# A change to a kernel

A Trainium2 kernel in raw Bass. Each change is traced through the code before it is run; then its result is given, and at the end why.

## The inputs

From the reference program:

~~~python
D_MODEL = 2048
BATCH = 1
SEQ = 512
DEPTH = 1
DEC_BATCH = 8
DEC_SEQ = 4
PAST_LEN = 4096
PAGE_SIZE = 128
HEAD_DIM = 128
N_META = 16
H_ATT = D_MODEL // 256
H_CONV = D_MODEL // 512
H_MLSTM = D_MODEL // 512
D_ATT = H_ATT * HEAD_DIM
D_CONV = H_CONV * HEAD_DIM
D_MLSTM = H_MLSTM * HEAD_DIM
D_MIX = D_ATT + D_CONV + D_MLSTM
CONV_WIDTH = 3
D_FF = 4 * D_MODEL
Q_BLOCK = 128
CHUNK = 128
D_IN = 3 * D_ATT + 3 * D_CONV + 4 * D_MLSTM + 2 * H_MLSTM
ALPHA = (2 * DEPTH) ** 0.25
BETA_INIT = (8 * DEPTH) ** -0.25
SB_SCALE = HEAD_DIM ** -0.5
SB_BIAS_INIT = -6.0
MLSTM_K_SCALE = HEAD_DIM ** -0.5
LN_EPS = 1e-5
RMS_EPS = 1e-6
kernel_name = 'hymba_sb_conv_mlstm_step'
_drawn_inputs = setup_inputs
def setup_inputs(seed: int = 0) -> dict:
    key = jax.random.key(seed)
    ks = jax.random.split(key, 23)
    f32 = jnp.float32
    n_pages = PAST_LEN // PAGE_SIZE
    n_phys = (DEC_BATCH * n_pages * 5) // 4
    def nrm(k, shape, scale=1.0):
        return jax.random.normal(k, shape, f32) * scale
    page_table = jax.random.permutation(ks[4], n_phys)[: DEC_BATCH * n_pages]
    page_table = page_table.reshape(DEC_BATCH, n_pages).astype(jnp.int32)
    return {
        'x_prompt': nrm(ks[0], (BATCH, SEQ, D_MODEL)),
        'x_sample': nrm(ks[1], (DEC_BATCH, DEC_SEQ, D_MODEL)),
        'cache_k': nrm(ks[2], (DEPTH, n_phys, PAGE_SIZE, H_ATT, HEAD_DIM)),
        'cache_v': nrm(ks[3], (DEPTH, n_phys, PAGE_SIZE, H_ATT, HEAD_DIM)),
        'page_table': page_table,
        'state_conv': nrm(ks[5], (DEPTH, DEC_BATCH, CONV_WIDTH - 1, D_CONV)),
        'state_C': nrm(ks[6], (DEPTH, DEC_BATCH, H_MLSTM, HEAD_DIM, HEAD_DIM), 0.1),
        'state_n': nrm(ks[7], (DEPTH, DEC_BATCH, H_MLSTM, HEAD_DIM), 0.1),
        'state_m': nrm(ks[8], (DEPTH, DEC_BATCH, H_MLSTM)),
        'meta_tokens': nrm(ks[9], (N_META, D_MODEL)),
        'w_in': nrm(ks[10], (DEPTH, D_MODEL, D_IN), D_MODEL ** -0.5),
        'sb_bias': SB_BIAS_INIT + nrm(ks[22], (DEPTH, H_ATT), 0.1),
        'conv_w': nrm(ks[11], (DEPTH, CONV_WIDTH, D_CONV), CONV_WIDTH ** -0.5),
        'b_i': nrm(ks[12], (DEPTH, H_MLSTM), 0.1),
        'b_f': 3.0 + nrm(ks[13], (DEPTH, H_MLSTM), 0.5),
        'g_mix': 1.0 + nrm(ks[14], (DEPTH, D_MIX), 0.05),
        'w_out': nrm(ks[15], (DEPTH, D_MIX, D_MODEL), BETA_INIT * D_MIX ** -0.5),
        'ln1_g': 1.0 + nrm(ks[16], (DEPTH, D_MODEL), 0.05),
        'ln1_b': nrm(ks[17], (DEPTH, D_MODEL), 0.02),
        'w_up': nrm(ks[18], (DEPTH, D_MODEL, D_FF), D_MODEL ** -0.5),
        'w_down': nrm(ks[19], (DEPTH, D_FF, D_MODEL), BETA_INIT * D_FF ** -0.5),
        'ln2_g': 1.0 + nrm(ks[20], (DEPTH, D_MODEL), 0.05),
        'ln2_b': nrm(ks[21], (DEPTH, D_MODEL), 0.02),
    }
def setup_inputs(seed=0):
    import zlib
    import numpy as np
    out = dict(_drawn_inputs(seed))
    spreads = {}
    factors = {'ln1_b': 2.687, 'ln2_b': 2.772}
    for name, (base, spread) in spreads.items():
        noise = np.random.default_rng([zlib.crc32(name.encode()), seed]).standard_normal(out[name].shape)
        drawn = base * np.exp(spread * noise) if base else spread * noise
        out[name] = __import__('jax').numpy.asarray(drawn.astype(out[name].dtype))
    for name, factor in factors.items():
        out[name] = (out[name] * factor).astype(out[name].dtype)
    return out
~~~

## The kernel

This version passes the check below. Parts that the changes do not touch are left out, as marked.

~~~python
from contextlib import ExitStack
import concourse.bass as bass
from concourse import mybir
F32 = mybir.dt.float32
F32R = mybir.dt.float32r
I32 = mybir.dt.int32
ALU = mybir.AluOpType
ACT = mybir.ActivationFunctionType
P = 128
D = 2048
KT = D // P
NMETA, SEQ = 16, 512
TP = NMETA + SEQ
NB, NQ = 8, 4
NS = NB * NQ
T = TP + NS
HALF = T // 2
NTT = 5
TAIL = T - 4 * P
TT = [(t * P, P if t < 4 else TAIL) for t in range(NTT)]
HA, HC, HM = 8, 4, 4
# ... lines 22 to 24 left out
SCALE = HD ** -0.5
# ... lines 26 to 32 left out
class Chain:
    def __init__(self, eng, sem, base=0):
        self.eng, self.sem, self.base, self.n = eng, sem, base, 0
    def __call__(self, ins):
        self.n += 1
        ins.then_inc(self.sem, 1)
# ... lines 39 to 47 left out
def load_keys(eng, dram, pages, b, s, slot):
    return [eng.dma_start(slot[32 * quarter:32 * (quarter + 1), :, :],
                          dram["cache_k"][0][page_of(eng, dram, pages, b * NPAGE + 8 * quarter + s)]
                          .rearrange("a (r i) h d -> i (a r) (h d)", i=32)) for quarter in range(4)]
# ... lines 52 to 55 left out
def phase_mix(nc, dram, keep):
    ident, ones, hT, qs, tn_dram = keep["ident"], keep["ones"], keep["hT"], keep["qs"], dram["tn_dram"]
    with ExitStack() as ctx:
# ... lines 59 to 72 left out
        left = sb("left", [P, T + 1])
# ... lines 74 to 79 left out
        bias8 = sb("bias8", [P, HA])
# ... lines 81 to 93 left out
        sext = sb("sext", [P, NB * (2 + NQ)])
# ... lines 95 to 113 left out
        consts, small_in, masks = sem("consts"), sem("small_in"), sem("masks")
# ... lines 115 to 118 left out
        (gate_ps, gate_act, gate_dve, cstate_ps, cnew_ps, cnew_done, cout_done, conv_done, conv_out, rowsel_done, rows_ps,
         rows_copied, c0_ps, c0_copied, sml_ps, w_done, qsc_done, num_ps, vwp_done, vws_done, cp_ps, cs_ps, head_done, e_arg,
         e_done, osig_done, kv_free, tn_done, m_out, c0_in, scratch_out, tn_out, bias_done, pages_in, keys_in) = (sem(x) for x in (
             "gate_ps gate_act gate_dve cstate_ps cnew_ps cnew_done cout_done conv_done conv_out rowsel_done rows_ps "
             "rows_copied c0_ps c0_copied sml_ps w_done qsc_done num_ps vwp_done vws_done cp_ps cs_ps head_done e_arg "
             "e_done osig_done kv_free tn_done m_out c0_in scratch_out tn_out bias_done pages_in keys_in").split())
# ... lines 125 to 131 left out
        def _(sp):
# ... lines 133 to 150 left out
            def load(u, parity, col):
                if isinstance(u, int) and u < 2:
# ... lines 153 to 187 left out
        def _(pe):
            mm, tr = nc.tensor.matmul, nc.tensor.transpose
            pe.wait_ge(consts, 2)
# ... lines 191 to 294 left out
            for c in range(HC):
                if c == 0:
                    pe.wait_ge(small_in, 16 * NSMALL)
# ... lines 298 to 331 left out
            def mlstm_head(m, last_head):
# ... lines 333 to 336 left out
                for n, base in enumerate((0, 32)):
                    for half in range(2):
                        mm(G[n][:, half, 0:HALF], ones[base:base + HM, :],
                           rowsel[base:base + HM, half * HALF:(half + 1) * HALF], start=True, stop=True)
                mm(B5[:, 0:NS], ones[64:64 + HM, :], rowsel[64:64 + HM, 0:NS], start=True, stop=True)\
# ... lines 342 to 346 left out
                def gather(n, k):
                    k0, kr = TT[k]
                    w = wml[n % 2]
                    for g, stat in ((0, kvn[0:kr, 0, k, :]), (1, ones[0:kr, :])):
# ... lines 351 to 380 left out
                mm(G[1][:, 1, NMETA:TAIL], ones[:, :], qsc[:, 1, :], start=False, stop=True)
                pe.wait_ge(c0_copied, m + 1)
                for b in range(NB):
                    last = mm(G[0][:, 1, NMETA + NQ * b:NMETA + NQ * (b + 1)], c0T[:, b, :],
                              qsc[:, 0, NQ * b:NQ * (b + 1)], start=False, stop=(b == NB - 1))
# ... lines 386 to 411 left out
        def _(ac):
            A = nc.scalar.activation
            step = Chain(ac, act)
            for n in range(XT):
# ... lines 416 to 418 left out
                A(xh[:, 4 * g:4 * g + 4, t0:t0 + r], (B4, B5, B6, B7)[g][:, 0:4 * r].rearrange("p (k r) -> p k r", k=4),
                  ACT.Copy).then_inc(xh_done, 1)
            def split(u, parity, uses, first=False):
                ac.wait_ge(raw_full[parity], uses)
                if not first:
                    ac.wait_ge(unit_done, u - 1)
                A(wh[parity][:, :, :], raw[parity][:, :, :], ACT.Copy).then_inc(hi_done, 1)
            def fills(parity, n):
                return 16 * (n + 1) if parity == 0 else 16 * n
            def evac(u, parity, out, scale=1.0, bank=None):
                ac.wait_ge(unit_done, u + 1)
                A(two(out), (G[parity] if bank is None else bank)[:, :, 0:HALF], ACT.Copy, scale=scale).then_inc(evac_done, 1)
# ... lines 431 to 433 left out
            A(two(prob[0][0:HM, :]), G[0][0:HM, :, 0:HALF], ACT.Copy).then_inc(gate_act, 1)
            A(two(prob[1][0:HM, :]), G[0][32:32 + HM, :, 0:HALF], ACT.Copy).then_inc(evac_done, 1)
# ... lines 436 to 443 left out
            A(rows[32:32 + HM, :], left[0:HM, 0:T], ACT.Exp, scale=-1.0)
            A(rows[64:64 + HM, 0:NS], prob[1][0:HM, 0:NS], ACT.Exp)
            A(small[0:HM, 64:64 + NB], prob[1][0:HM, NQ - 1:NS:NQ], ACT.Exp).then_inc(gate_act, 1)
            def kv_copy(n_before):
                ac.wait_ge(kvT_done, n_before + 1)
                A(kvn[:, 0, 0:4, :], B6[:, :].rearrange("p (t d) -> p t d", t=4), ACT.Copy)
                A(kvn[0:TAIL, :, 4, :], B7[0:TAIL, 0:2 * HD].rearrange("p (n d) -> p n d", n=2), ACT.Copy)\
                    .then_inc(kv_act, 1)
            def sigmoid(h, s, t, n):
# ... lines 453 to 457 left out
                ac.wait_ge(small_in, 16 * NSMALL)
                bias = bias_h[s][0:r, 0:1]
                if t == 4:
                    for half in range(2):
                        ins = A(prob[0][0:r, half * HALF:(half + 1) * HALF], S45[half][0:r, 0:HALF], ACT.Sigmoid,
                                bias=bias, scale=SCALE)
                else:
                    ins = A(prob[n % 2][0:r, 0:w], S45[(t + 1) % 2][0:r, 0:w], ACT.Sigmoid, bias=bias, scale=SCALE)
                ins.then_inc(p_done, 1)
            def copy_aT(h, t, n):
                r = TT[t][1]
                ac.wait_ge(aT_ps, 5 * h + n + 1)
                if t == 4:
                    A(attnT4[:, 0:4, :], B6[:, 0:4 * r].rearrange("p (k r) -> p k r", k=4), ACT.Copy)
                    A(attnT4[0:r, 4, :], B6[0:r, 4 * r:5 * r], ACT.Copy).then_inc(aT_done, 1)
                else:
                    A(attnT[:, t % 2, 0:t + 1, :], B6[:, 0:(t + 1) * P].rearrange("p (k r) -> p k r", k=t + 1),
                      ACT.Copy).then_inc(aT_done, 1)
            ac.wait_ge(small_in, 16 * NSMALL)
            with ac.Fori(0, HA // 2) as i:
                for s in range(2):
# ... lines 479 to 482 left out
                    A(bias_h[s][:, :], bias8[:, bass.ds(h, 1)], ACT.Copy).then_inc(bias_done, 1)
                    ac.wait_ge(kv_free, h + 1)
                    kv_copy(h)
                    A(qs[:, bass.ds(h, 1), :], prj[s][0][:, TP:T].rearrange("p (a n) -> p a n", a=1), ACT.Copy)
                    for j in range(3):
                        evac(u0 + j, (q + j) % 2, prj[1 - s][j])
                        if j == 0:
                            split(u0 + 2, q, fills(q, 3 * i + fill0 + 2))
                            ac.wait_ge(bias_done, h + 1)
# ... lines 492 to 503 left out
            for c in range(HC):
# ... lines 505 to 514 left out
                A(cout[:, :], B6[0:2 + 2 * NB, 0:HD], ACT.Copy).then_inc(cout_done, 1)
# ... lines 516 to 522 left out
            def mlstm_head(m, last_head):
                kv_copy(HA + m)
                ac.wait_ge(rows_ps, m + 1)
                A(two(prob[0][:, :]), G[0][:, :, 0:HALF], ACT.Copy)
                A(two(kept[:, :]), G[1][:, :, 0:HALF], ACT.Copy)
                A(sbc[:, :], B5[:, 0:NS], ACT.Copy).then_inc(rows_copied, 1)
# ... lines 529 to 544 left out
                for n, bank in enumerate((B6, B7)):
                    ins = A(c0T[:, 4 * n:4 * n + 4, :], bank[:, :].rearrange("p (b v) -> p b v", b=4), ACT.Copy)
                ins.then_inc(c0_copied, 1)
# ... lines 548 to 552 left out
                if not last_head:
# ... lines 554 to 557 left out
                    ml_split(m + 2, 0) if not (isinstance(m, int) and m == HM - 2) else None
# ... lines 559 to 570 left out
        def _(dv):
# ... lines 572 to 580 left out
            def split(u, parity):
                dv.wait_ge(hi_done, u + 1)
                V.tensor_tensor(wl[parity][:, :, :], raw[parity][:, :, :], wh[parity][:, :, :].bitcast(F32),
                                ALU.subtract).then_inc(lo_done, 1)
# ... lines 585 to 588 left out
            ig, f, cf, lf, x1, m_run = prob[0], prob[1], kept, attn[0], attn[1], left
            bi, bf, m0, seg_tmp = small[0:HM, 0:1], small[0:HM, 1:2], small[0:HM, 2:2 + NB], small[0:HM, 16:16 + NB]
            def seg(x, q=0):
                return x[0:HM, TP + q:T:NQ]
            g4 = slice(0, HM)
            dv.wait_ge(masks, 1)
            dv.wait_ge(small_in, 16 * NSMALL)
# ... lines 596 to 599 left out
            step(V.memset(left[g4, 0:T], 1.0))
            dv.wait_ge(gate_act, 2)
            step(V.scalar_tensor_tensor(lf[g4, :], f[g4, :], 0.0, x1[g4, :], ALU.min, ALU.subtract))
            step(V.memset(seg(left), 0.0))
            step(V.tensor_tensor_scan(cf[g4, :], left[g4, 0:T], lf[g4, :], 0.0, ALU.mult, ALU.add))
# ... lines 605 to 614 left out
            V.tensor_copy(small[g4, 80:80 + NB], seg(m_run, NQ - 1))
            step(V.tensor_tensor(rows[g4, :], cf[g4, :], m_run[g4, 0:T], ALU.subtract))
            for q in range(NQ):
                ins = V.tensor_tensor(f[g4, q:NS:NQ], seg(rows, q), m0, ALU.add)
            ins.then_inc(gate_dve, 1)
# ... lines 620 to 623 left out
            step(V.memset(left[:, 0:1], 1.0))
# ... lines 625 to 628 left out
            def stick(h, t, n):
# ... lines 630 to 639 left out
                step(V.tensor_tensor_scan(left[0:r, 1:w + 1], newest_first, newest_first, 1.0, ALU.mult, ALU.bypass))
                if t == 4:
                    V.tensor_copy(tn[:, bass.ds(h, 1)], left[0:r, T:T + 1]).then_inc(tn_done, 1)
                if n >= 2:
                    dv.wait_ge(aT_ps, 5 * h + n - 1)
                V.tensor_tensor(a[:, 0:w], p[:, 0:w], left[0:r, 0:w][:, ::-1], ALU.mult).then_inc(a_done, 1)
# ... lines 646 to 674 left out
            for c in range(HC):
# ... lines 676 to 683 left out
                step(V.tensor_tensor(us[:, :, 2:2 + NQ], cc[:, TP:T].rearrange("p (b q) -> p b q", b=NB),
# ... lines 685 to 688 left out
                V.tensor_copy(cnew[:, 2:2 + 2 * NB].rearrange("p (b j) -> p b j", b=NB), us[:, :, NQ:NQ + 2])\
# ... lines 690 to 692 left out
                for j in range(3):
                    w = convw[:, c, j:j + 1]
                    if j == 0:
                        V.tensor_scalar(y[:, 0:TP], uext[:, 0:TP], w, None, ALU.mult)
                        step(V.tensor_scalar(ys, us[:, :, 0:NQ], w, None, ALU.mult))
                    else:
                        V.scalar_tensor_tensor(y[:, 0:TP], uext[:, j:j + TP], w, y[:, 0:TP], ALU.mult, ALU.add)
                        step(V.scalar_tensor_tensor(ys, us[:, :, j:j + NQ], w, ys, ALU.mult, ALU.add))
# ... lines 701 to 706 left out
            def mlstm_head(m, last_head):
# ... lines 708 to 714 left out
                for q in range(NQ):
                    ins = V.tensor_tensor(qsc[:, 1, q:NS:NQ], qsc[:, 0, q:NS:NQ],
                                          n0T[:, bass.ds(m, 1), :].rearrange("p a b -> p (a b)"), ALU.mult)
                ins.then_inc(qsc_done, 1)
# ... lines 719 to 730 left out
                for n, k in enumerate(ML_ORDER):
# ... lines 732 to 734 left out
                    if k == 4:
                        step(V.tensor_tensor(w[0:kr, 512:T], w[0:kr, 512:T], mask_tail_le[:, :], ALU.mult))
                        V.tensor_copy(ecol[0:kr, 4, 0:1], w[0:kr, TP - 1:TP])
                        step(V.tensor_copy(ecol[0:kr, 4, 1:1 + NB], w[0:kr, TP + NQ - 1:T:NQ]))
# ... lines 739 to 742 left out
                    if k == 4:
                        ins = V.tensor_tensor(w[0:kr, 512:T], w[0:kr, 512:T], B5[0:kr, 0:TAIL], ALU.mult)
                    else:
                        V.tensor_tensor(w[:, k0:512], w[:, k0:512], B4[:, k0:512], ALU.mult)
                        ins = V.tensor_tensor(w[:, 512:TP], w[:, 512:TP], B5[:, 0:NMETA], ALU.mult)
                    ins.then_inc(w_done, 1)
# ... lines 749 to 753 left out
                for k in range(NTT):
                    kr = NMETA if k == 4 else P
                    ins = V.tensor_scalar(vw[0:kr, k, :], kvn[0:kr, 0, k, :], ecol[0:kr, k, 0:1], None, ALU.mult)
                ins.then_inc(vwp_done, 1)
# ... lines 758 to 770 left out
                for b in range(NB):
                    ins = V.tensor_scalar(vw[0:TAIL, b, :], kvn[0:TAIL, 0, 4, :], ecol[0:TAIL, 4, 1 + b:2 + b], None, ALU.mult)
                ins.then_inc(vws_done, 1)
                if not last_head and not (isinstance(m, int) and m == HM - 2):
# ... lines 775 to 781 left out
                for b in range(NB):
                    last = NQ * b + NQ - 1
                    ins = V.scalar_tensor_tensor(c0[:, b, :], c0[:, b, :], sbc[:, last:last + 1],
                                                 G[0][:, b // 4, b % 4 * P:(b % 4 + 1) * P], ALU.mult, ALU.add)
                ins.then_inc(head_done, 1)
# ... lines 787 to 798 left out
        def _(po):
            G_ = nc.gpsimd
            step = Chain(po, pool)
            def select(ap, op, base, pattern, fill):
                return G_.affine_select(out=ap, in_=ap, compare_op=op, fill=fill, base=base, pattern=pattern,
                                        channel_multiplier=1)
            step(G_.memset(ident[:, :], 0.0))
            select(ident[:, :], ALU.not_equal, 0, [[-1, P]], 1.0).then_inc(consts, 1)
            G_.memset(ones[:, :], 1.0).then_inc(consts, 1)
            po.dma_start(small[0:HM, 0:1], dram["b_i"][0].rearrange("(m a) -> m a", a=1)).then_inc(small_in, 16)
            po.dma_start(small[0:HM, 1:2], dram["b_f"][0].rearrange("(m a) -> m a", a=1)).then_inc(small_in, 16)
            with nc.allow_non_contiguous_dma("a few hundred words"):
                po.dma_start(small[0:HM, 2:2 + NB], dram["state_m"][0].rearrange("b m -> m b")).then_inc(small_in, 16)
                for c in range(HC):
                    po.dma_start(convw[:, c, :], dram["conv_w"][0, :, c * P:(c + 1) * P].rearrange("j p -> p j"))\
                        .then_inc(small_in, 16)
            po.dma_start(cstate, dram["state_conv"][0].rearrange("b j d -> (b j) d")).then_inc(small_in, 16)
            po.dma_start(n0nat[:, :, :], dram["state_n"][0]).then_inc(small_in, 16)
            po.dma_start(bias8[:, :], every_partition(dram["sb_bias"], HA)).then_inc(small_in, 16)
            step(G_.memset(rows[:, :], 0.0))
            step(G_.memset(onehot3[:, :], 0.0))
            for base in (0, 32, 64):
                step(select(onehot3[:, :], ALU.not_equal, -base, [[-1, HM]], 1.0))
            step(G_.memset(mask_lt[:, :], 1.0))
            step(select(mask_lt[:, :], ALU.is_gt, 0, [[-1, P]], 0.0))
            step(G_.memset(mask_le[:, :], 1.0))
            step(G_.affine_select(out=mask_le[:, :], in_=mask_le[:, :], compare_op=ALU.is_ge, fill=0.0, base=0,
                                  pattern=[[1, P]], channel_multiplier=-1))
            same = mask_tail[:, 512:T].rearrange("p (g j) -> p g j", j=NQ)
            step(G_.memset(mask_tail[:, :], 1.0))
            step(select(same, ALU.is_ge, 0, [[-NQ, TAIL // NQ], [0, NQ]], 0.0))
            step(G_.affine_select(out=same, in_=same, compare_op=ALU.is_ge, fill=0.0, base=NQ - 1,
                                  pattern=[[NQ, TAIL // NQ], [0, NQ]], channel_multiplier=-1))
            step(G_.memset(mask_tail[0:NMETA, 512:TP], 1.0))
            step(G_.tensor_copy(mask_tail_le[:, :], mask_tail[:, 512:T]))
            step(G_.affine_select(out=mask_tail_le[:, :], in_=mask_tail_le[:, :], compare_op=ALU.is_ge, fill=0.0, base=0,
                                  pattern=[[1, TAIL]], channel_multiplier=-1))
            step(select(mask_tail[:, 512:T], ALU.is_gt, 0, [[-1, TAIL]], 0.0))
            step(G_.affine_select(out=mask_tail[:, 0:512], in_=mask_tail[:, 0:512], compare_op=ALU.is_ge, fill=0.0,
# ... lines 838 to 882 left out
def phase_decode(nc, dram, keep):
    ident, ones, hT, qs = keep["ident"], keep["ones"], keep["hT"], keep["qs"]
    NJ = HA // 2
    STEPS = 8
    NR = PAGE // 32
    ROW = HA * HD
    with ExitStack() as ctx:
        def sb(name, shape, dt=F32):
            return ctx.enter_context(nc.sbuf_tensor("dec_" + name, shape, dt))
        def sem(name):
            return ctx.enter_context(nc.semaphore("dec_" + name))
        def ps(name, shape):
            return ctx.enter_context(nc.psum_tensor("dec_" + name, shape, F32))
        k_nat = [first_keys(keep["raw"]), sb("k_nat1", [P, NR, ROW])]
        kT = [sb(f"kT{i}", [P, NR, HA, 4, 32]) for i in range(2)]
        v_nat = [sb(f"v_nat{i}", [P, 4, ROW]) for i in range(2)]
        qd = sb("qd", [P, NJ, 2, 4, 32])
        prob, kept = sb("prob", [P, 1024]), sb("kept", [P, 1024])
        left, a = sb("left", [P, 1025]), sb("a", [P, 1024])
        aT = sb("aT", [P, STEPS, NJ, 4, 2 * NQ])
        o_sb = sb("o_sb", [P, 2 * HD])
        pages, g_mix = keep["pages"], keep["g_mix"]
        raw, wh0, wl0 = keep["raw"], keep["wh0"], keep["wl0"]
        brow = sb("brow", [P, 1])
        tnrow = sb("tnrow", [1, NB, HA, NQ])
        mrow = sb("mrow", [1, NJ, 4, 2, NQ])
        bias8 = sb("bias8", [1, HA])
        bias_row = sb("bias_row", [1, NJ, 4, 2, NQ])
        mcol = sb("mcol", [P, 1])
        sq = [sb(f"sq{i}", [P, T]) for i in range(4)]
        sd, rs = sb("sd", [P, T]), sb("rs", [P, T])
        pick = sb("pick", [P, 63])
        spread = sb("spread", [P, KT, P])
        eps = sb("eps", [P, 1])
        R, R2 = ps("R", [P, 2, 512]), ps("R2", [P, 512])
        S = ps("S", [P, 2, 512])
        O = ps("O", [P, 512])
        X6, X7 = ps("X6", [P, 512]), ps("X7", [P, 512])
        k_in = [sem(f"k_in{i}") for i in range(2)]
# ... lines 922 to 932 stand in the diff
        def _(sp):
            sp.sem_inc(k_in[0], 64)
            def load_k(b, s):
                if not (isinstance(b, int) and b == 0 and s < 2):
                    sp.wait_ge(kt_done, 8 * b + s - 1)
                for load in load_keys(sp, dram, pages, b, s, k_nat[s % 2]):
                    load.then_inc(k_in[s % 2], 16)
            def load_v(b, s):
                if not (isinstance(b, int) and b == 0 and s < 2):
                    sp.wait_ge(av_done, 8 * b + s - 1)
                for quarter in range(4):
                    src = dram["cache_v"][0][page_of(sp, dram, pages, b * NPAGE + 8 * quarter + s)].rearrange("a t h d -> (a t) (h d)")
                    sp.dma_start(v_nat[s % 2][:, quarter, :], src).then_inc(v_in[s % 2], 16)
            load_k(0, 1)
            sp.dma_start(bias8[:, :], dram["sb_bias"]).then_inc(small_in, 16)
            with nc.allow_non_contiguous_dma("a vector of the width"):
                sp.dma_start(g_mix[:, :], dram["g_mix"][0].rearrange("(k p) -> p k", p=P)).then_inc(g_in, 16)
            with nc.allow_non_contiguous_dma("256 words"):
                for b in range(NB):
                    sp.dma_start(tnrow[:, b, :, :], dram["tn_dram"][NQ * b:NQ * (b + 1), :].rearrange("(a q) h -> a h q", a=1))\
                        .then_inc(small_in, 16)
            for s in range(2, STEPS):
                load_k(0, s)
            load_k(1, 0)
            load_v(0, 0)
            load_k(1, 1)
            load_v(0, 1)
            for s in range(2, STEPS):
                load_k(1, s)
                load_v(0, s)
            with sp.Fori(2, NB) as b:
                for s in range(STEPS):
                    load_k(b, s)
                    load_v(b - 1, s)
            for s in range(STEPS):
                load_v(NB - 1, s)
            sp.wait_ge(kt_done, 8 * NB)
            for u in range(2):
                sp.dma_start(raw[:, u, :, :], dram["w_out"][0][:, u * P:(u + 1) * P].rearrange("(k p) n -> p k n", p=P))\
                    .then_inc(w_in[u], 16)
            sp.wait_ge(w_in[1], 16)
        @block.gpsimd
# ... lines 975 to 993 stand in the diff
            G_.memset(pick[:, 31:32], 1.0).then_inc(norm_consts, 1)
            G_.affine_select(out=spread[:, :, :].rearrange("p (i j) c -> p i j c", j=4),
                             in_=spread[:, :, :].rearrange("p (i j) c -> p i j c", j=4), compare_op=ALU.not_equal, fill=1.0,
                             base=0, pattern=[[-1, 4], [-32, 4], [0, P]], channel_multiplier=1).then_inc(norm_consts, 1)
            with po.Fori(1, NB) as b:
                po.wait_ge(qk_done, 8 * b)
                queries(b)
        @block.vector
# ... lines 1002 to 1014 stand in the diff
                    dv.wait_ge(qk_done, 8 * b + s - 1)
                V.transpose(flat(kT[s % 2][:, :, :, :, :].rearrange("p r h b i -> p r (h b i)")), flat(k_nat[s % 2][:, :, :]))\
                    .then_inc(kt_done, 1)
            def stick(b):
                dv.wait_ge(p_done, b + 1)
                step(V.tensor_scalar(kept[:, :], prob[:, :], -1.0, 1.0, ALU.mult, ALU.add))
                V.tensor_tensor_scan(left[:, 1:1025], kept[:, ::-1], kept[:, ::-1], 1.0, ALU.mult, ALU.bypass)\
                    .then_inc(t_done, 1)
                dv.wait_ge(t_ps, b + 1)
                total = X6[0:1, 0:P].rearrange("a (j w g q) -> a j w g q", j=NJ, w=4, g=2)
                step(V.tensor_copy(mrow[:, :, 3, :, :], tnrow[:, bass.ds(b, 1), :, :].rearrange("a b (j g) q -> a (b j) g q", g=2)))
                for w in (2, 1, 0):
                    ins = V.tensor_tensor(mrow[:, :, w, :, :], mrow[:, :, w + 1, :, :], total[:, :, w + 1, :, :], ALU.mult)
                    if w:
                        step(ins)
                ins.then_inc(m_done, 1)
                dv.wait_ge(m_ps, b + 1)
                step(V.tensor_copy(mcol[:, :], X6[:, P:P + 1]))
                V.scalar_tensor_tensor(a[:, :], prob[:, :], mcol[:, 0:1], left[:, 0:1024][:, ::-1], ALU.mult, ALU.mult)\
                    .then_inc(a_done, 1)
                return
            D_B = 5
            def add_output(b):
                dv.wait_ge(oT_ps, b + 1)
                for g in range(2):
                    src = X7[:, g * P:(g + 1) * P].rearrange("p (j c) -> p j c", j=NJ)[:, :, NQ * g:NQ * (g + 1)]
                    out = hT[:, g:HA:2, bass.ds(TP + NQ * b, NQ)]
                    ins = V.tensor_tensor(out, out, src, ALU.add)
                ins.then_inc(o_added, 1)
            def head_norm(i):
                h, c = divmod(i, 2)
                end = TP if h < HA and c else (c + 1) * HALF
                x = hT[:, h, c * HALF:end]
                dv.wait_ge(bc_ps, i + 1)
                V.scalar_tensor_tensor(x, x, g_mix[:, h:h + 1], SPREAD[i % 3][:, 0:end - c * HALF], ALU.mult, ALU.mult)\
# ... lines 1050 to 1055 stand in the diff
            assert step.n == D_B
            with dv.Fori(1, NB) as b:
                step.restart(D_B * b)
                for s in range(STEPS):
                    k_transpose(b, s)
                add_output(b - 1)
                stick(b)
            dv.wait_ge(g_in, 16)
            for i in range(2 * KT):
                head_norm(i)
            dv.wait_ge(w_hi0, 1)
            V.tensor_tensor(wl0[:, :, :], raw[:, 0, :, :], wh0[:, :, :].bitcast(F32), ALU.subtract).then_inc(w_lo0, 1)
            add_output(NB - 1)
# ... lines 1069 to 1077 stand in the diff
                    .then_inc(p_done, 1)
                ac.wait_ge(aT_ps, b + 1)
                for n, x in enumerate((X6, X7)):
                    ins = A(aT[:, 4 * n:4 * n + 4, :, :, :].rearrange("p s j w c -> p (s j w c)"), x[:, :], ACT.Copy)
                ins.then_inc(aT_done, 1)
# ... lines 1083 to 1094 stand in the diff
                probabilities(b)
            ac.wait_ge(w_in[0], 16)
            A(wh0[:, :, :], raw[:, 0, :, :], ACT.Copy).then_inc(w_hi0, 1)
            output(NB - 1)
        @block.tensor
        def _(pe):
            mm, tr = nc.tensor.matmul, nc.tensor.transpose
            def scores(b, s):
# ... lines 1103 to 1108 stand in the diff
                            last = mm(S[32 * j:32 * (j + 1), s // 4, (s % 4) * P:(s % 4 + 1) * P], qd[:, j, g, db, :],
                                      kT[s % 2][:, :, 2 * j + g, db, :], start=(g == 0 and db == 0), stop=(g == 1 and db == 3))
                last.then_inc(qk_done, 1)
            def weigh(b, s):
                pe.wait_ge(v_in[s % 2], 64 * (4 * b + s // 2 + 1))
                for quarter in range(4):
                    for j in range(NJ):
                        last = mm(O[32 * j:32 * j + 2 * NQ, 0:2 * HD], aT[:, s, j, quarter, :],
                                  v_nat[s % 2][:, quarter, 2 * HD * j:2 * HD * (j + 1)],
                                  start=(s == 0 and quarter == 0), stop=(s == STEPS - 1 and quarter == 3))
                last.then_inc(av_done, 1)
            def join(b):
                pe.wait_ge(t_done, b + 1)
                mm(X6[0:1, 0:P], left[:, 1024:1025], ident[:, :], start=True, stop=True).then_inc(t_ps, 1)
                pe.wait_ge(m_done, b + 1)
                mm(X6[:, P:P + 1], mrow[:, :, :, :, :].rearrange("a j w g q -> a (j w g q)"), ones[0:1, 0:1], start=True, stop=True)\
                    .then_inc(m_ps, 1)
                pe.wait_ge(a_done, b + 1)
                for s in range(STEPS):
                    last = tr((X6, X7)[s // 4][:, (s % 4) * P:(s % 4 + 1) * P], a[:, s * P:(s + 1) * P], ident[:, :])
                last.then_inc(aT_ps, 1)
                pe.wait_ge(aT_done, b + 1)
            def out_transpose(b):
                pe.wait_ge(o_copied, b + 1)
                for g in range(2):
# ... lines 1134 to 1143 stand in the diff
                    i = s // 2
                    pe.wait_ge(norm_consts, 4)
                    pe.wait_ge(sq_done, 4 * i + 4)
                    for c in range(2):
                        for j in range(4):
# ... lines 1149 to 1154 stand in the diff
                    scores(b, s)
                    weigh(b - 1, s)
                out_transpose(b - 1)
                join(b)
            pe.wait_ge(rs_done, 1)
            for s in range(STEPS):
                weigh(NB - 1, s)
                for i in range(4 * s, 4 * s + 4):
                    if i >= 3:
                        pe.wait_ge(hn_done, i - 2)
                    mm(SPREAD[i % 3][:, 0:HALF], spread[:, i // 2, :], rs[:, i % 2 * HALF:(i % 2 + 1) * HALF], start=True, stop=True)\
                        .then_inc(bc_ps, 1)
            out_transpose(NB - 1)
def product(mm, out, w_hi, w_lo, x_hi, x_lo, tiles, cols):
    for n, (wk, xk) in enumerate(tiles):
        mm(out, w_hi[wk], x_hi[:, xk, cols], start=(n == 0), stop=False)
        mm(out, w_hi[wk], x_lo[:, xk, cols], start=False, stop=False)
        last = mm(out, w_lo[wk], x_hi[:, xk, cols], start=False, stop=(n == len(tiles) - 1))
    return last
def product_as_ready(pe, mm, ready, tiles, units, x_hi, x_lo):
    for n, k in enumerate(tiles):
        pe.wait_ge(ready, n + 1)
        for G, w_hi, w_lo in units:
            for c in range(2):
                out, cols = G[:, c, 0:HALF], slice(c * HALF, (c + 1) * HALF)
                mm(out, w_hi[:, k, :], x_hi[:, k, cols], start=(n == 0), stop=False)
                mm(out, w_hi[:, k, :], x_lo[:, k, cols], start=False, stop=False)
                last = mm(out, w_lo[:, k, :], x_hi[:, k, cols], start=False, stop=(n == len(tiles) - 1))
    return last
HEADS = [*range(HA, KT), *range(HA)]
def phase_out(nc, dram, keep, big):
    ones, hT = keep["ones"], keep["hT"]
    mh, ml, raw, wh, wl = (big[x] for x in ("mh", "ml", "raw", "wh", "wl"))
    y = hT
    with ExitStack() as ctx:
# ... lines 1190 to 1204 left out
        (hi_done, lo_done, unit_done, y_done, consts, small_in, sq_done, sq_ps, sd_done, hn_done,
         hh_done, hl_done, total_done, mean_ps, shift_done, c_done, c2_done, c2_ps, sd1_done, rs1_done, t_done,
         x1_done, x1h_done, x1l_done, pair_done, dve) = (sem(x) for x in (
             "hi_done lo_done unit_done y_done consts small_in sq_done sq_ps sd_done hn_done "
# ... lines 1209 to 1213 left out
        def _(sp):
            w_out = dram["w_out"][0].rearrange("(k p) n -> p k n", p=P)
            def load(u, parity):
                if not (isinstance(u, int) and u < 2):
# ... lines 1218 to 1223 left out
            with nc.allow_non_contiguous_dma("three vectors of the width"):
                for n, name in enumerate(("ln1_g", "ln1_b")):
                    sp.dma_start(vecs[:, n, :], dram[name][0].rearrange("(k p) -> p k", p=P)).then_inc(small_in, 16)
# ... lines 1227 to 1239 left out
        def _(po):
            G_ = nc.gpsimd
            G_.memset(eps[:, 0:1], RMS_EPS)
            G_.memset(eps[:, 1:2], LN_EPS).then_inc(consts, 1)
            for n in range(KT):
                po.wait_ge(y_done, n + 1)
                if n == 0:
                    ins = G_.tensor_copy(total[:, :], y[:, 0, :])
                else:
                    po.wait_ge(total_done, n)
                    ins = G_.tensor_tensor(total[:, :], total[:, :], y[:, n, :], ALU.add)
                ins.then_inc(total_done, 1)
        @block.tensor
        def _(pe):
            mm = nc.tensor.matmul
            pe.wait_ge(sq_done, 1)
            mm(R[:, 0, 0:HA * NS], ones[:, :], flat(sq_s[:, :, :]), start=True, stop=True).then_inc(sq_ps, 1)
            def unit(u, parity):
                pe.wait_ge(lo_done, u + 1)
                if not (isinstance(u, int) and u < 2):
# ... lines 1260 to 1271 left out
            for c, cols in enumerate(HALVES):
                last = mm(R[:, c, 0:HALF], ones[:, :], total[:, cols], start=True, stop=True)
            last.then_inc(mean_ps, 1)
            for n in range(KT // 2):
                pe.wait_ge(pair_done, n + 1)
                for c, cols in enumerate(HALVES):
                    last = mm(G[2][:, c, 0:HALF], ones[:, :], sq[2 * n % 4][:, cols], start=(n == 0), stop=(n == KT // 2 - 1))
# ... lines 1279 to 1283 left out
        def _(ac):
            A = nc.scalar.activation
            def split(u, parity, fills, first):
                ac.wait_ge(raw_full[parity], 16 * fills)
                if not first:
                    ac.wait_ge(unit_done, u - 1)
                A(wh[parity][:, :, :], raw[parity][:, :, :], ACT.Copy).then_inc(hi_done, 1)
            def high(h):
                A(mh[:, h, :], hT[:, h, :], ACT.Copy).then_inc(hh_done, 1)
            ac.sem_inc(hi_done, 1)
            ac.wait_ge(consts, 1)
            A(sq_s[:, :, :], hT[:, 0:HA, TP:T], ACT.Square).then_inc(sq_done, 1)
            for h in range(HA, HA + 4):
                high(h)
            ac.wait_ge(sq_ps, 1)
            A(flat(sd_s[:, :, :]), R[:, 0, 0:HA * NS], ACT.Sqrt, scale=1.0 / HD, bias=eps[:, 0:1]).then_inc(sd_done, 1)
            for h in range(HA + 4, KT):
                high(h)
            ac.wait_ge(hn_done, 1)
# ... lines 1303 to 1311 left out
            A(two(shift[:, :]), R[:, :, 0:HALF], ACT.Copy, scale=-1.0 / D).then_inc(shift_done, 1)
# ... lines 1313 to 1319 left out
            ac.wait_ge(small_in, 32)
            for k in range(KT):
# ... lines 1322 to 1324 left out
                A(mh[:, k, :], y[:, k, :], ACT.Copy).then_inc(x1h_done, 1)
        @block.vector
        def _(dv):
            V = nc.vector
            step = Chain(dv, dve)
            def split(u, parity):
                dv.wait_ge(hi_done, u + 1)
                V.tensor_tensor(wl[parity][:, :, :], raw[parity][:, :, :], wh[parity][:, :, :].bitcast(F32), ALU.subtract)\
                    .then_inc(lo_done, 1)
# ... lines 1334 to 1340 left out
            dv.wait_ge(sd_done, 1)
            step(V.reciprocal(rs_s[:, :, :], sd_s[:, :, :]))
            for h in range(HA):
                ins = V.scalar_tensor_tensor(hT[:, h, TP:T], hT[:, h, TP:T], keep["g_mix"][:, h:h + 1], rs_s[:, h, :],
                                             ALU.mult, ALU.mult)
            ins.then_inc(hn_done, 1)
# ... lines 1347 to 1388 left out
def phase_ff(nc, dram, keep, big):
# ... lines 1390 to 1395 left out
    with ExitStack() as ctx:
# ... lines 1397 to 1470 left out
        def _(ac):
            A = nc.scalar.activation
            def split(u, parity, fills=0, downs=None):
                if not (isinstance(fills, int) and fills == 0):
                    ac.wait_ge(raw_full[parity], 16 * fills)
                if downs is not None:
                    ac.wait_ge(down_ps, downs)
                A(wh[parity][:, :, :], raw[parity][:, :, :], ACT.Copy).then_inc(hi_done, 1)
# ... lines 1479 to 1483 left out
            def high(t, j, ub):
                ac.wait_ge(u2_done, t + 1)
                A(uh[ub][:, j, :], u2[j % 2][:, :], ACT.Copy).then_inc(uh_done, 1)
# ... lines 1487 to 1522 left out
        def _(dv):
            V = nc.vector
            def split(u, parity):
                dv.wait_ge(hi_done, u + 1)
                V.tensor_tensor(wl[parity][:, :, :], raw[parity][:, :, :], wh[parity][:, :, :].bitcast(F32), ALU.subtract)\
                    .then_inc(lo_done, 1)
# ... lines 1529 to 1534 left out
            def add(b, n):
                dv.wait_ge(down_ps, KT * b + n + 1)
                if isinstance(b, int) and b == 0:
# ... lines 1538 to 1587 left out
def phase_end(nc, dram, keep):
    ident, y = keep["ident"], keep["hT"]
    with ExitStack() as ctx:
# ... lines 1591 to 1598 left out
        eps = sb("eps", [P, 1])
        X = [ctx.enter_context(nc.psum_tensor(f"end_X{i}", [P, 4, 512], F32)) for i in range(2)]
        small_in, consts, y_ps, moments, sd_done, scale_done, norm_done, gain_done, out_ready, dve = (sem(x) for x in (
            "small_in consts y_ps moments sd_done scale_done norm_done gain_done out_ready dve".split()))
        stored = [sem(f"stored{i}") for i in range(2)]
        block = ctx.enter_context(nc.Block())
        @block.sync
        def _(sp):
            sp.dma_start(gain[:, :], every_partition(dram["ln2_g"], D)).then_inc(small_in, 16)
            sp.dma_start(offset[:, :], every_partition(dram["ln2_b"], D)).then_inc(small_in, 16)
            yp, ys = dram["y_prompt"][0], dram["y_sample"].rearrange("b q d -> (b q) d")
            for t, (t0, r) in enumerate(TT):
                o = out[t % 2]
                sp.wait_ge(out_ready, t + 1)
                if t == 0:
                    sp.dma_start(yp[0:P - NMETA, :], o[NMETA:P, :]).then_inc(stored[0], 16)
                elif t < 4:
                    sp.dma_start(yp[t0 - NMETA:t0 - NMETA + P, :], o[:, :]).then_inc(stored[t % 2], 16)
                else:
                    sp.dma_start(yp[SEQ - NMETA:SEQ, :], o[0:NMETA, :]).then_inc(stored[0], 16)
                    sp.dma_start(ys, o[NMETA:TAIL, :]).then_inc(stored[0], 16)
            sp.wait_ge(stored[0], 64)
            sp.wait_ge(stored[1], 32)
        @block.tensor
        def _(pe):
            for t, (t0, r) in enumerate(TT):
                if t >= 2:
                    pe.wait_ge(norm_done, t - 1)
                for k in range(KT):
                    last = nc.tensor.transpose(X[t % 2][0:r, k // 4, (k % 4) * P:(k % 4 + 1) * P], y[:, k, t0:t0 + r], ident[:, :])
                last.then_inc(y_ps, 1)
        @block.vector
        def _(dv):
            V = nc.vector
            step = Chain(dv, dve)
# ... lines 1634 to 1642 stand in the diff
                for k in range(4):
                    ins = V.bn_stats(stats[0:r, k, :], X[s][0:r, k, :])
                step(ins)
                V.bn_aggr(mv[0:r, s, 0:2], stats[0:r, :, :].rearrange("p a b -> p (a b)")).then_inc(moments, 1)
                dv.wait_ge(sd_done, t + 1)
                step(V.reciprocal(mv[0:r, s, 2:3], mv[0:r, s, 2:3]))
                V.scalar_tensor_tensor(mv[0:r, s, 3:4], mv[0:r, s, 0:1], -1.0, mv[0:r, s, 2:3], ALU.mult, ALU.mult)\
                    .then_inc(scale_done, 1)
                if t > 0:
                    finish(t - 1)
            finish(NTT - 1)
        @block.scalar
        def _(ac):
            A = nc.scalar.activation
            ac.wait_ge(consts, 1)
            for t, (t0, r) in enumerate(TT):
                s = t % 2
                ac.wait_ge(moments, t + 1)
                A(mv[0:r, s, 2:3], mv[0:r, s, 1:2], ACT.Sqrt, bias=eps[0:r, 0:1]).then_inc(sd_done, 1)
                ac.wait_ge(scale_done, t + 1)
                if t >= 2:
                    ac.wait_ge(stored[s], 16 * (t // 2))
                A(out[s][0:r, :].rearrange("p (a b) -> p a b", a=4), X[s][0:r, :, :], ACT.Identity,
                  scale=mv[0:r, s, 2:3], bias=mv[0:r, s, 3:4]).then_inc(norm_done, 1)
        @block.gpsimd
        def _(po):
            nc.gpsimd.memset(eps[:, :], LN_EPS).then_inc(consts, 1)
            po.wait_ge(small_in, 32)
            for t, (t0, r) in enumerate(TT):
                o = out[t % 2][0:r, :]
                po.wait_ge(gain_done, t + 1)
                nc.gpsimd.tensor_tensor(o, o, offset[0:r, :], ALU.add).then_inc(out_ready, 1)
def phase_mlp(nc, dram, keep):
    with ExitStack() as ctx:
        big = {n: ctx.enter_context(nc.sbuf_tensor("big_" + n, [P, KT, T], F32R)) for n in ("mh", "ml")}
# ... lines 1678 to 1687 left out
_OUTS = [("y_prompt", (1, SEQ, D)), ("y_sample", (NB, NQ, D)),
         ("k_prompt", (1, 1, TP, HA, HD)), ("v_prompt", (1, 1, TP, HA, HD)), ("conv_prompt", (1, 1, 2, HC * HD)),
         ("C_prompt", (1, 1, HM, HD, HD)), ("n_prompt", (1, 1, HM, HD)), ("m_prompt", (1, 1, HM)),
         ("k_sample", (1, NB, NQ, HA, HD)), ("v_sample", (1, NB, NQ, HA, HD)), ("conv_sample", (1, NB, 2, HC * HD)),
         ("C_sample", (1, NB, HM, HD, HD)), ("n_sample", (1, NB, HM, HD)), ("m_sample", (1, NB, HM))]
def program(nc, dram):
    with ExitStack() as ctx:
        def sb(name, shape, dt=F32):
            return ctx.enter_context(nc.sbuf_tensor(name, shape, dt))
        keep = {
            "ident": sb("ident", [P, P]), "ones": sb("ones", [P, P]),
            "hT": sb("hT", [P, KT, T]),
            "qs": sb("qs", [P, HA, NS]),
# ... lines 1701 to 1708 left out
def kernel(**inputs):
# ... lines 1710 to 1721 left out
    dram["tn_dram"] = nc.dram_tensor("tn_scratch", (NS, HA), F32, kind="Internal").ap()
# ... lines 1723 to 1725 left out
~~~

## The check

Each version is built for the chip and then run in the instruction-level simulator with its race detector on. The run must end, and the outputs must be finite and agree with the reference within bounds. A version can fail by a data race, a semaphore race, a deadlock, NaN or inf, wrong values, a read of memory that it has not written, or a refusal by the build. The simulator fills memory that was never written with NaN and refuses most reads of bytes that still belong to an earlier tile. The race detector takes semaphore waits and drains, with what follows from them, as order. Queue order serves between TensorE's matmuls and transposes, except in the row-tile case below; on another engine it does not order a compute instruction's write after an earlier compute instruction's read, whatever the distance. It also counts as data races, when nothing orders them, two engines on one PSUM bank and 32-partition quadrant, reads included; two matmuls from different row tiles of one tiling mode into one bank and quadrant; and two Pool instructions in which different Q7 cores both read or both write the same 16 partitions, the cores being counted from each operand's start partition. A wait on an engine's compute instruction covers its earlier compute instructions. Most reads of SBUF or PSUM bytes last written under another tensor's name are refused, padding included.

## Change 1, to the kernel above

~~~diff
--- before.py
+++ after.py
@@ -922,11 +922,11 @@
         v_in = [sem(f"v_in{i}") for i in range(2)]
         w_in = [sem(f"w_in{i}") for i in range(2)]
         (small_in, consts, kt_done, qk_done, av_done, q_done, p_done, t_done, t_ps, m_done, m_ps, a_done, aT_ps, aT_done,
-         o_copied, oT_ps, o_added, dve, bias_ps, bias_done, bias_row_done, g_in, w_hi0, w_lo0, norm_consts, sq_done, sq_ps, sd_done, rs_done,
+         o_copied, oT_ps, o_added, dve, bias_ps, bias_done, bias_row_done, g_in, w_hi0, w_lo0, qd_zero, q_act, norm_consts, sq_done, sq_ps, sd_done, rs_done,
          bc_ps, hn_done) = (sem(x) for x in (
              "small_in consts kt_done qk_done av_done q_done p_done t_done t_ps m_done m_ps a_done aT_ps aT_done "
              "o_copied oT_ps o_added dve bias_ps bias_done bias_row_done "
-             "g_in w_hi0 w_lo0 norm_consts sq_done sq_ps sd_done rs_done bc_ps hn_done").split())
+             "g_in w_hi0 w_lo0 qd_zero q_act norm_consts sq_done sq_ps sd_done rs_done bc_ps hn_done").split())
         SPREAD = (R[:, 0, :], R[:, 1, :], R2)
         block = ctx.enter_context(nc.Block())
         @block.sync
@@ -975,19 +975,19 @@
         def _(po):
             G_ = nc.gpsimd
             G_.memset(eps[:, :], RMS_EPS)
-            G_.memset(left[:, 0:1], 1.0)
-            G_.memset(qd[:, :, :, :, :], 0.0).then_inc(consts, 1)
-            po.wait_ge(consts, 1)
-            def queries(b):
-                for g in range(2):
+            G_.memset(left[:, 0:1], 1.0).then_inc(consts, 1)
+            po.wait_ge(qd_zero, 1)
+            def queries(b, groups=(0, 1)):
+                for g in groups:
                     for quarter in range(4):
                         for db in range(4):
                             c = 8 * quarter + NQ * g
                             ins = G_.tensor_copy(qd[32 * quarter:32 * (quarter + 1), :, g, db, c:c + NQ],
                                                  qs[32 * db:32 * (db + 1), g:HA:2, bass.ds(NQ * b, NQ)])
                 ins.then_inc(q_done, 1)
-            queries(0)
+            queries(0, (0,))
             po.wait_ge(q_done, 1)
+            po.wait_ge(q_act, 1)
             G_.memset(pick[:, :], 0.0).then_inc(norm_consts, 1)
             G_.memset(spread[:, :, :], 0.0).then_inc(norm_consts, 1)
             po.wait_ge(norm_consts, 2)
@@ -1002,13 +1002,8 @@
         def _(dv):
             V = nc.vector
             step = Chain(dv, dve)
+            V.memset(qd[:, :, :, :, :], 0.0).then_inc(qd_zero, 1)
             V.memset(O[:, :], 0.0)
-            dv.wait_ge(small_in, 16 * (1 + NB))
-            for w in range(4):
-                for q in range(NQ):
-                    ins = V.tensor_copy(bias_row[:, :, w, :, q], bias8[:, :].rearrange("a (j g) -> a j g", g=2))
-            ins.then_inc(bias_row_done, 1)
-            dv.wait_ge(consts, 1)
             def k_transpose(b, s):
                 dv.wait_ge(k_in[s % 2], 64 * (4 * b + s // 2 + 1))
                 if not (isinstance(b, int) and b == 0 and s < 2):
@@ -1050,6 +1045,13 @@
                     .then_inc(hn_done, 1)
             for s in range(STEPS):
                 k_transpose(0, s)
+                if s == 3:
+                    dv.wait_ge(small_in, 16 * (1 + NB))
+                    for w in range(4):
+                        for q in range(NQ):
+                            ins = V.tensor_copy(bias_row[:, :, w, :, q], bias8[:, :].rearrange("a (j g) -> a j g", g=2))
+                    ins.then_inc(bias_row_done, 1)
+            dv.wait_ge(consts, 1)
             dv.wait_ge(sd_done, 1)
             V.reciprocal(rs[:, :], sd[:, :]).then_inc(rs_done, 1)
             stick(0)
@@ -1069,9 +1071,13 @@
         @block.scalar
         def _(ac):
             A = nc.scalar.activation
-            ac.wait_ge(bias_ps, 1)
-            A(brow[:, :], X6[:, P:P + 1], ACT.Copy).then_inc(bias_done, 1)
-            ac.wait_ge(bias_done, 1)
+            ac.wait_ge(qd_zero, 1)
+            for quarter in range(4):
+                for db in range(4):
+                    c = 8 * quarter + NQ
+                    ins = A(qd[32 * quarter:32 * (quarter + 1), :, 1, db, c:c + NQ], qs[32 * db:32 * (db + 1), 1:HA:2, 0:NQ],
+                            ACT.Copy)
+            ins.then_inc(q_act, 1)
             def probabilities(b):
                 ac.wait_ge(qk_done, 8 * b + 8)
                 A(prob[:, :].rearrange("p (a n) -> p a n", a=2), S[:, :, :], ACT.Sigmoid, bias=brow[:, 0:1], scale=SCALE)\
@@ -1083,12 +1089,16 @@
             def output(b):
                 ac.wait_ge(av_done, 8 * b + 8)
                 A(o_sb[:, :], O[:, 0:2 * HD], ACT.Copy).then_inc(o_copied, 1)
+            ac.wait_ge(consts, 1)
             for h in range(KT):
                 if h >= 4:
                     ac.wait_ge(sq_ps, h // 4)
                 A(sq[h % 4][:, :], hT[:, h, :], ACT.Square).then_inc(sq_done, 1)
             ac.wait_ge(sq_ps, KT // 4)
             A(two(sd[:, :]), R[:, :, 0:HALF], ACT.Sqrt, scale=1.0 / HD, bias=eps[:, 0:1]).then_inc(sd_done, 1)
+            ac.wait_ge(bias_ps, 1)
+            A(brow[:, :], X6[:, P:P + 1], ACT.Copy).then_inc(bias_done, 1)
+            ac.wait_ge(bias_done, 1)
             probabilities(0)
             with ac.Fori(1, NB) as b:
                 output(b - 1)
@@ -1103,6 +1113,8 @@
                 pe.wait_ge(kt_done, 8 * b + s + 1)
                 if s == 0:
                     pe.wait_ge(q_done, b + 1)
+                    if isinstance(b, int) and b == 0:
+                        pe.wait_ge(q_act, 1)
                 for g in range(2):
                     for db in range(4):
                         for j in range(NJ):
@@ -1134,10 +1146,6 @@
                     last = tr(X7[:, g * P:(g + 1) * P], o_sb[:, g * HD:(g + 1) * HD], ident[:, :])
                 last.then_inc(oT_ps, 1)
                 pe.wait_ge(o_added, b + 1)
-            pe.wait_ge(bias_row_done, 1)
-            mm(X6[:, P:P + 1], bias_row[:, :, :, :, :].rearrange("a j w g q -> a (j w g q)"), ones[0:1, 0:1], start=True, stop=True)\
-                .then_inc(bias_ps, 1)
-            pe.wait_ge(bias_done, 1)
             for s in range(STEPS):
                 scores(0, s)
                 if s % 2 == 1:
@@ -1149,6 +1157,9 @@
                             last = mm(R[32 * j:32 * (j + 1), c, 0:HALF], pick[:, 31 - i:63 - i], sq[j][:, c * HALF:(c + 1) * HALF],
                                       start=(i == 0), stop=(i == 3))
                     last.then_inc(sq_ps, 1)
+            pe.wait_ge(bias_row_done, 1)
+            mm(X6[:, P:P + 1], bias_row[:, :, :, :, :].rearrange("a j w g q -> a (j w g q)"), ones[0:1, 0:1], start=True, stop=True)\
+                .then_inc(bias_ps, 1)
             join(0)
             with pe.Fori(1, NB) as b:
                 for s in range(STEPS):
@@ -1634,9 +1645,9 @@
             def finish(t):
                 r = TT[t][1]
                 o = out[t % 2][0:r, :]
+                dv.wait_ge(small_in, 32)
                 dv.wait_ge(norm_done, t + 1)
                 V.tensor_tensor(o, o, gain[0:r, :], ALU.mult).then_inc(gain_done, 1)
-            dv.wait_ge(small_in, 32)
             for t, (t0, r) in enumerate(TT):
                 s = t % 2
                 dv.wait_ge(y_ps, t + 1)
~~~

### Trace

1. The hunks, in order.
- H1: new semaphores `qd_zero`, `q_act`.
- H2 (Pool): the `qd` memset leaves; `consts` now comes from the `left[:, 0:1]` memset; Pool waits on `qd_zero`, copies only g=0 for b=0, then waits on `q_act`.
- H3 (DVE): `qd` memset added as first instruction; the `bias_row` copies and the `consts` wait leave the head.
- H4 (DVE): the `bias_row` copies go after `k_transpose(0, 3)`; `dv.wait_ge(consts, 1)` follows the loop.
- H5 (ACT): the `brow` copy leaves the head; 16 copies `qs` to `qd[..., 1, db, ...]`, increment `q_act`.
- H6 (ACT): `ac.wait_ge(consts, 1)` before the squares; the `brow` copy from `X6[:, 128:129]` goes after the Sqrt.
- H7 (PE): waits on `q_act` in `scores(0, 0)`.
- H8 (PE): the bias matmul and `pe.wait_ge(bias_done, 1)` removed from the head.
- H9 (PE): the bias matmul goes just before `join(0)`, with no `bias_done` wait after it.
- H10 (`phase_end`, DVE): `small_in >= 32` moves into `finish`.

2. Writers of `qd` after the DVE memset. Pool and ACT both wait `qd_zero >= 1`, raised by `V.memset(qd...)` itself, so both write after the zeroing. Pool writes index g=0, columns 0:4, 8:12, 16:20, 24:28; ACT writes g=1, columns 4:8, 12:16, 20:24, 28:32, from `qs[..., 1:HA:2, 0:NQ]`, the values the old formula `c = 8*quarter + NQ*g` gave for g=1, b=0. The bytes are disjoint. Out shape [32, 4, 4] matches in shape [32, 4, 4]; both start at multiples of 32, both SBUF fp32. PE reads after `q_done >= 1` and `q_act >= 1`.

3. Later trips of `queries`. `q_done` still rises once per call: 1 for b=0, 2 for b=1, 8 for b=7, against `pe.wait_ge(q_done, b + 1)`. Trip b=1 overwrites the g=1 columns that ACT wrote; `po.wait_ge(q_act, 1)` and `po.wait_ge(qk_done, 8)` both precede it. Closed.

4. `consts`. One increment, from the `left[:, 0:1]` memset, which covers the earlier `eps` memset. ACT reads `eps` in the Sqrt after `ac.wait_ge(consts, 1)`; DVE reads `left[:, 0:1024]` in `stick(0)` after `dv.wait_ge(consts, 1)`. Pool lost its own wait on `consts`: its copies touch `qd` and `qs`, not `eps` or `left`, and `po.wait_ge(q_done, 1)` covers both memsets before `pick` and `spread`.

5. Is there a cycle? DVE: `k_transpose(0, 2)` needs `qk_done >= 1`, which needs `kt_done >= 1`, `q_done`, `q_act`; those need only `qd_zero`. At s=3 DVE waits `small_in >= 144`: SP issues `bias8` (16) and eight `tnrow` loads (128) before `load_k(0, 2)`, with no wait in front, total 144. PE at s=1 needs `norm_consts >= 4` (Pool, after `q_act`) and `sq_done >= 4` (ACT, after `consts`). PE at s=7 raises `sq_ps` to 4; ACT runs the Sqrt, then waits `bias_ps`, which PE raises after `bias_row_done`, set back at s=3. `probabilities(0)` needs `qk_done >= 8`, already met. DVE's `stick(0)` then gets `p_done`. No cycle.

6. H8 removed `pe.wait_ge(bias_done, 1)`. Does anything else order the ACT read of `X6[:, 128:129]` before PE's next writes into the `X6` bank? `join(0)` begins with `pe.wait_ge(t_done, 1)` and writes `X6[0:1, 0:128]`, same bank, quadrant 0, later `X6[:, 128:129]` itself. The Trainium skill, PSUM — Partial Sum Buffer, states that two engines on one bank and quadrant collide even at different addresses, so disjoint columns do not help. The chain: the ACT copy raises `bias_done`; `ac.wait_ge(bias_done, 1)` precedes the Sigmoid, which raises `p_done` to 1; `dv.wait_ge(p_done, 1)` precedes the scan, which raises `t_done` to 1; PE waits on it. The read is complete before the first `join` matmul. DVE's reads of `X6` come after `t_ps` and `m_ps`, further down the same chain.

7. The bias matmul itself. It reads `bias_row`, written in full (w 0..3, q 0..3, 128 elements) by DVE, last copy raising `bias_row_done`. It has `start=True`, and no other group is open in `X6` at that point. ACT reads after `bias_ps >= 1`. `brow` is written before the Sigmoid reads it as bias, with the same-engine wait on `bias_done` kept. The scores use `S` and the norm sums `R`, and no earlier access to `X6` appears in the phase.

8. The `O` memset. `V.memset(O[:, :], 0.0)` carries no increment. Its first other user is `weigh(0, 0)` on PE, long after `pe.wait_ge(kt_done, 1)`; `kt_done` is raised by a later DVE instruction and so covers it. ACT's `output(0)` follows `av_done >= 8`.

9. Removed waits ahead of `k_transpose(0, 0)`. The transposes formerly followed `small_in` and `consts`. They read `k_nat`, guarded by `k_in`, and write `kT`; neither depends on those semaphores. `k_in[0]` gets its first 64 from `sp.sem_inc`, standing for keys loaded in the earlier phase; that load and the block boundary are left out. `tnrow`, read in `stick(0)`, is still behind `small_in >= 144`, now waited at s=3. `k_in` itself: `load_k(0, 2)` waits `kt_done >= 1`, which follows DVE's wait for 64, so 64 and 128 stay separate; likewise `load_k(0, 3)` behind `kt_done >= 2`.

10. Neighbours of the new instructions. On ACT, 16 copies write disjoint bytes of `qd` and read `qs`; the squares that follow read `hT` and write `sq`. On DVE the `bias_row` copies write disjoint elements and sit between transposes of other tensors. The rule on two Pool instructions is a question for H2: the consecutive `tensor_copy` calls write 32 partitions from operand start, so cores 0 and 1 counted from each start. Earlier the full 128-partition `qd` memset was on Pool and needed a wait; it is gone. The `left[:, 0:1]` memset, 128 partitions, is now followed by the copies with no wait on its completion: core 2 writes partitions 32–47 of `left`, while the quarter=1 copy has core 0 writing partitions 32–47 of `qd`. Likewise `eps`. That matches the check's wording: different Q7 cores both write the same 16 partitions.

11. Correction to step 4, and test of step 10. Step 4 compared bytes only. In the passing code `po.wait_ge(consts, 1)` stood between all three 128-partition memsets and the 32-partition copies. Now only `po.wait_ge(qd_zero, 1)` stands there, and `qd_zero` comes from DVE's first instruction, which has no wait on Pool. So nothing orders the `left` memset (cores 2, 4, 6 on partitions 32, 64, 96) before the copies into quarters 1..3 (core 0 on those partitions). Among the copies themselves, each partition group is always written by the same core, and each read group db always read by cores 0, 1, so they agree with each other; `po.wait_ge(q_done, 1)` before the `pick` memset separates the two mappings at the other end. At this end the separation is lost. The rule as stated names partitions, not bytes or tensors.

12. H10. `finish(t)` waits `small_in >= 32` before reading `gain`; both loads sum to 32, and the statistics before it read neither `gain` nor `offset`. Closed.

13. Weighing. Counts, the `X6` chain and the deadlock check all close. One fault remains: the `eps` and `left` memsets and the quarter=1 copy into `qd[32:64]` are Pool instructions writing partitions 32–47 from different cores with no wait between them, on every schedule. The doubt is whether the detector applies that rule across different tensors. The forecast is a data race at the start of `phase_decode`.

Verdict before the run: it fails with a data race (chance of passing: 35 in 100).

### Result

The version failed with a data race.

~~~text
RaceCondition: Serialization hazard (Pool instruction with Q7 core 2 writing SBUF partitions 32-47 then Pool instruction with Q7 core 0 writing SBUF partitions 32-47): the earlier instruction is Pool instruction #116 and engine Pool is only synchronized with Pool instructions through #114 when the current instruction issues; two Q7 cores both reading, or both writing, the same 16 SBUF partitions at the same time can corrupt data and hang the Pool engine (seen on trn2 hardware). Make the Pool engine wait for the earlier instruction's completion before it issues the current one.
Earlier instruction:
I-8229 :  PL Memset out=[dt.float32@dec_left_set:[[1025, 128], [1, 1]]] mode=Const constant=1065353216  update:S[dec_consts]++1
Current instruction:
I-8235 :  PL TensorCopy out=[dt.float32@dec_qd_set+32776:[[1024, 32], [256, 4], [1, 4]]] in=[dt.float32@qs_set:[[256, 32], [64, 4], [1, 4]]] 
~~~

## Trying a fix

Steps 10 and 11 found it: the earlier instruction #116 is the `left` memset, core 2 on partitions 32-47; the current one is the quarter=1, db=0 copy, core 0 there. Pool is synchronized only through #114. A wait on `consts` after that memset covers `eps` and `left`.

~~~diff
--- before.py
+++ after.py
@@ -977,4 +977,5 @@
             G_.memset(eps[:, :], RMS_EPS)
             G_.memset(left[:, 0:1], 1.0).then_inc(consts, 1)
+            po.wait_ge(consts, 1)
             po.wait_ge(qd_zero, 1)
             def queries(b, groups=(0, 1)):
~~~

The `left` memset raises `consts` to 1 and completes after the `eps` memset, so the wait orders both before every copy. It needs no other engine and adds no increment, so no count moves and no cycle arises. The copies keep one core mapping until the `q_done` wait, and later trips follow `qk_done`. The remaining risk is a fault further on that this early stop hid, chiefly in the moved bias path. Chance of passing: 88 in 100.

The patched version passed the check.

The run confirms that the wait on `consts` removes the reported race and that no second fault shows in the simulator; the patched version was not run on a chip. It cures the fault with a real completion wait, and covers `eps` too, though the message named only `left`. Pool gives up overlapping its two memsets with its first copies; the DVE zeroing and the ACT copies stay. The run tested the hunks together, so none is proven alone.

## Why change 1 failed

The rule comes from the check: two Pool instructions in which different Q7 cores both read, or both write, the same 16 partitions need a completion wait or an explicit drain between them. The kernel had one, `po.wait_ge(consts, 1)` after the `qd` memset. The Trainium skill, GPSIMD Engine Reference, states that consecutive Pool instructions are no barrier between cores, so harm on trn2 hardware is possible, as the message says; this kernel on a chip: not run.

The trace in hindsight. The forecast was right. Steps 10 and 11 decided it and hold. Step 4 dismissed the lost wait by comparing bytes; step 11 corrected it. The result settles step 13's doubt: the rule applies across tensors. Step 5 was loose in saying that the chain behind `k_transpose(0, 2)` needs only `qd_zero`: `kt_done` also needs `k_in[0]`, which SP raises at its start without a wait, so its finding of no cycle stands. Step 9 rested on left-out lines for the first keys; the patched version keeps its edits and passed, in the simulator only.

To carry over. When a wait is removed or replaced on the Pool queue, check whether Pool instructions that it kept apart have operands that start at different partitions, so that different Q7 cores both read, or both write, the same 16 partitions, even in different tensors. A wait on another engine's semaphore orders them only if its increment itself follows, directly or through a chain of waits, the completion of the earlier Pool instruction.
